# Attention heads: hi/lo packing of the meta key tile, a second PSUM bank for the first head's score tails, and a new order for the start-up stage

A Trainium2 kernel in raw Bass, reviewed for correctness before it was run.

## The reference

~~~python
import jax, jax.numpy as jnp
from jax import lax
import numpy as np
D_MODEL = 1024
BATCH = 1
SEQ = 1024
DEPTH = 1
N_META = 16
EPS = 1e-6
MLA_HEADS = 8
Q_LORA_RANK = 384
KV_LORA_RANK = 256
QK_NOPE_DIM = 128
QK_ROPE_DIM = 64
V_HEAD_DIM = 128
MLA_WIDTH = MLA_HEADS * V_HEAD_DIM
ROPE_THETA = 10000.0
Q_BLOCK = 128
HGRN_KEY_DIM = 128
HGRN_HEADS = D_MODEL // HGRN_KEY_DIM
HGRN_VAL_DIM = D_MODEL // HGRN_HEADS
HGRN_K_WIDTH = HGRN_HEADS * HGRN_KEY_DIM
HGRN_V_WIDTH = HGRN_HEADS * HGRN_VAL_DIM
CHUNK = 64
SUB_CHUNK = 16
N_SUB = CHUNK // SUB_CHUNK
HGRN_PAD = CHUNK - N_META
D_FF = -(-8 * D_MODEL // (3 * 256)) * 256
IN_SIZES = [Q_LORA_RANK, KV_LORA_RANK, QK_ROPE_DIM,
            HGRN_K_WIDTH, HGRN_K_WIDTH, HGRN_K_WIDTH, HGRN_V_WIDTH, HGRN_V_WIDTH,
            D_MODEL, D_MODEL]
IN_WIDTH = int(sum(IN_SIZES))
IN_SPLIT = [int(v) for v in np.cumsum(IN_SIZES)[:-1]]
kernel_name = "hybrid_mla_hgrn2_gated_encoder"
def rms_norm(x, gain):
    xf = x.astype(jnp.float32)
    y = xf * lax.rsqrt(jnp.mean(xf * xf, axis=-1, keepdims=True) + EPS)
    return (y * gain.astype(jnp.float32)).astype(x.dtype)
def rope_tables(length):
    inv = ROPE_THETA ** (-jnp.arange(0, QK_ROPE_DIM, 2, dtype=jnp.float32) / QK_ROPE_DIM)
    ang = jnp.arange(length, dtype=jnp.float32)[:, None] * inv[None, :]
    return jnp.cos(ang), jnp.sin(ang)
def apply_rope(x, cos, sin):
    xf = x.astype(jnp.float32)
    x1, x2 = jnp.split(xf, 2, axis=-1)
    return jnp.concatenate([x1 * cos - x2 * sin, x2 * cos + x1 * sin], axis=-1).astype(x.dtype)
def mla(c_q, c_kv, k_rope_raw, g_cq, g_ckv, w_uq, w_ukv, cos, sin):
    B, L, _ = c_q.shape
    q = (rms_norm(c_q, g_cq) @ w_uq).reshape(B, L, MLA_HEADS, QK_NOPE_DIM + QK_ROPE_DIM)
    q_nope, q_rope = q[..., :QK_NOPE_DIM], q[..., QK_NOPE_DIM:]
    q_rope = apply_rope(q_rope, cos[:, None, :], sin[:, None, :])
    kv = (rms_norm(c_kv, g_ckv) @ w_ukv).reshape(B, L, MLA_HEADS, QK_NOPE_DIM + V_HEAD_DIM)
    k_nope, v = kv[..., :QK_NOPE_DIM], kv[..., QK_NOPE_DIM:]
    k_rope = apply_rope(k_rope_raw, cos, sin)
    scale = (QK_NOPE_DIM + QK_ROPE_DIM) ** -0.5
    def attend(qn, qr):
        s = (jnp.einsum('bqhd,bkhd->bhqk', qn, k_nope)
             + jnp.einsum('bqhr,bkr->bhqk', qr, k_rope)).astype(jnp.float32) * scale
        p = jax.nn.softmax(s, axis=-1).astype(v.dtype)
        return jnp.einsum('bhqk,bkhd->bqhd', p, v)
    o_meta = attend(q_nope[:, :N_META], q_rope[:, :N_META])
    n_blk = (L - N_META) // Q_BLOCK
    def blocks(t):
        return jnp.moveaxis(t[:, N_META:].reshape(B, n_blk, Q_BLOCK, *t.shape[2:]), 1, 0)
    o_real = lax.map(lambda a: attend(a[0], a[1]), (blocks(q_nope), blocks(q_rope)))
    o_real = jnp.moveaxis(o_real, 0, 1).reshape(B, L - N_META, MLA_HEADS, V_HEAD_DIM)
    return jnp.concatenate([o_meta, o_real], axis=1).reshape(B, L, MLA_WIDTH)
def gla_chunkwise(q, k, v, g):
    B, H, T, dk = q.shape
    dv = v.shape[-1]
    n = T // CHUNK
    def chunks(t):
        return jnp.moveaxis(t.reshape(B, H, n, CHUNK, t.shape[-1]), 2, 0)
    valid = (jnp.arange(CHUNK)[None, :] < (jnp.arange(N_SUB)[:, None] + 1) * SUB_CHUNK)[:, :, None]
    causal = jnp.tril(jnp.ones((CHUNK, CHUNK), dtype=bool))
    def step(S, inp):
        q_c, k_c, v_c, g_c = inp
        b = jnp.cumsum(g_c, axis=2)
        bs = b.reshape(B, H, N_SUB, SUB_CHUNK, dk)
        gs = g_c.reshape(B, H, N_SUB, SUB_CHUNK, dk)
        b_ref = bs[:, :, :, 0] - gs[:, :, :, 0]
        q_r = q_c.reshape(B, H, N_SUB, SUB_CHUNK, dk) * jnp.exp(bs - b_ref[:, :, :, None])
        expo = b_ref[:, :, :, None, :] - b[:, :, None, :, :]
        k_r = jnp.where(valid, k_c[:, :, None] * jnp.exp(jnp.where(valid, expo, 0.0)), 0.0)
        a = jnp.einsum('bhitd,bhisd->bhits', q_r, k_r).reshape(B, H, CHUNK, CHUNK)
        a = jnp.where(causal, a, 0.0)
        o = jnp.einsum('bhts,bhsv->bhtv', a, v_c) + jnp.einsum('bhtd,bhdv->bhtv', q_c * jnp.exp(b), S)
        b_last = b[:, :, -1:]
        S = jnp.exp(b_last)[:, :, 0, :, None] * S + jnp.einsum(
            'bhcd,bhcv->bhdv', k_c * jnp.exp(b_last - b), v_c)
        return S, o
    S0 = jnp.zeros((B, H, dk, dv), jnp.float32)
    _, o = lax.scan(step, S0, (chunks(q), chunks(k), chunks(v), chunks(g)))
    return jnp.moveaxis(o, 0, 2).reshape(B, H, T, dv)
def hgrn2(q_raw, f_fwd, f_bwd, i_raw, g_raw, lb, g_norm):
    B, L, _ = q_raw.shape
    pad = ((0, 0), (0, 0), (HGRN_PAD, 0), (0, 0))
    def heads(t, d):
        return jnp.pad(t.reshape(B, L, HGRN_HEADS, d).transpose(0, 2, 1, 3), pad)
    q = heads(jax.nn.silu(q_raw), HGRN_KEY_DIM)
    v = heads(i_raw, HGRN_VAL_DIM)
    def direction(f_logit, lb_d, flip):
        f = lb_d + (1.0 - lb_d) * jax.nn.sigmoid(f_logit.astype(jnp.float32))
        k = heads((1.0 - f).astype(q.dtype), HGRN_KEY_DIM)
        g = heads(jnp.log(f), HGRN_KEY_DIM)
        if flip:
            rev = lambda t: jnp.flip(t, axis=2)
            return rev(gla_chunkwise(rev(q), rev(k), rev(v), rev(g)))
        return gla_chunkwise(q, k, v, g)
    o = direction(f_fwd, lb[0], False) + direction(f_bwd, lb[1], True)
    o = rms_norm(o[:, :, HGRN_PAD:], g_norm)
    o = o.transpose(0, 2, 1, 3).reshape(B, L, HGRN_V_WIDTH).astype(q_raw.dtype)
    return o * jax.nn.silu(g_raw)
def setup_inputs(seed: int = 0) -> dict:
    key = jax.random.key(seed)
    ks = jax.random.split(key, 20)
    f32 = jnp.float32
    nrm = lambda k, shape, fan_in: jax.random.normal(k, shape, f32) * fan_in ** -0.5
    gain = lambda k, shape: 1.0 + 0.02 * jax.random.normal(k, shape, f32)
    return {
        "x": jax.random.normal(ks[0], (BATCH, SEQ, D_MODEL), f32),
        "meta_tokens": jax.random.normal(ks[1], (N_META, D_MODEL), f32),
        "g_mix_pre": gain(ks[2], (DEPTH, D_MODEL)),
        "w_in": nrm(ks[3], (DEPTH, D_MODEL, IN_WIDTH), D_MODEL),
        "g_cq": gain(ks[4], (DEPTH, Q_LORA_RANK)),
        "g_ckv": gain(ks[5], (DEPTH, KV_LORA_RANK)),
        "w_uq": nrm(ks[6], (DEPTH, Q_LORA_RANK, MLA_HEADS * (QK_NOPE_DIM + QK_ROPE_DIM)), Q_LORA_RANK),
        "w_ukv": nrm(ks[7], (DEPTH, KV_LORA_RANK, MLA_HEADS * (QK_NOPE_DIM + V_HEAD_DIM)), KV_LORA_RANK),
        "lb_logits": 0.1 * jax.random.normal(ks[8], (DEPTH + 1, 2, HGRN_K_WIDTH), f32),
        "g_hgrn": gain(ks[9], (DEPTH, HGRN_VAL_DIM)),
        "w_o": nrm(ks[10], (DEPTH, D_MODEL, D_MODEL), D_MODEL),
        "g_mix_post": gain(ks[11], (DEPTH, D_MODEL)),
        "g_ffn_pre": gain(ks[12], (DEPTH, D_MODEL)),
        "w_gate": nrm(ks[13], (DEPTH, D_MODEL, D_FF), D_MODEL),
        "w_up": nrm(ks[14], (DEPTH, D_MODEL, D_FF), D_MODEL),
        "w_down": nrm(ks[15], (DEPTH, D_FF, D_MODEL), D_FF),
        "g_ffn_post": gain(ks[16], (DEPTH, D_MODEL)),
    }
def reference(x, meta_tokens, g_mix_pre, w_in, g_cq, g_ckv, w_uq, w_ukv, lb_logits, g_hgrn,
              w_o, g_mix_post, g_ffn_pre, w_gate, w_up, w_down, g_ffn_post):
    B = x.shape[0]
    meta = jnp.broadcast_to(meta_tokens.astype(x.dtype)[None], (B, N_META, D_MODEL))
    h = jnp.concatenate([meta, x], axis=1)
    L = h.shape[1]
    cos, sin = rope_tables(L)
    lb_all = jnp.cumsum(jax.nn.softmax(lb_logits.astype(jnp.float32), axis=0), axis=0)
    for l in range(DEPTH):
        hn = rms_norm(h, g_mix_pre[l])
        proj = hn @ w_in[l]
        c_q, c_kv, k_rope, hq, hf_fwd, hf_bwd, hi, hg, gate_a, gate_h = jnp.split(proj, IN_SPLIT, axis=-1)
        a = mla(c_q, c_kv, k_rope, g_cq[l], g_ckv[l], w_uq[l], w_ukv[l], cos, sin)
        r = hgrn2(hq, hf_fwd, hf_bwd, hi, hg, lb_all[l], g_hgrn[l])
        mixed = jax.nn.sigmoid(gate_a) * a + jax.nn.sigmoid(gate_h) * r
        h = h + rms_norm(mixed @ w_o[l], g_mix_post[l])
        hn = rms_norm(h, g_ffn_pre[l])
        ff = (jax.nn.silu(hn @ w_gate[l]) * (hn @ w_up[l])) @ w_down[l]
        h = h + rms_norm(ff, g_ffn_post[l])
    return h[:, N_META:]
_drawn_inputs = setup_inputs
def setup_inputs(seed=0):
    import zlib
    import numpy as np
    out = dict(_drawn_inputs(seed))
    spreads = {}
    factors = {'meta_tokens': 2.798,
     'g_cq': 8.0,
     'g_ckv': 8.0,
     'lb_logits': 22.475,
     'g_hgrn': 25.128,
     'g_mix_post': 3.428,
     'g_ffn_pre': 3.474,
     'g_ffn_post': 17.473}
    for name, (base, spread) in spreads.items():
        noise = np.random.default_rng([zlib.crc32(name.encode()), seed]).standard_normal(out[name].shape)
        drawn = base * np.exp(spread * noise) if base else spread * noise
        out[name] = __import__('jax').numpy.asarray(drawn.astype(out[name].dtype))
    for name, factor in factors.items():
        out[name] = (out[name] * factor).astype(out[name].dtype)
    return out
~~~

## The kernel before

This version passed the check below.

Parts that the change does not touch are left out, as marked.

~~~python
from contextlib import ExitStack
import numpy as np
import concourse.bass as bass
from concourse import mybir
F32 = mybir.dt.float32
F32R = mybir.dt.float32r
U32 = mybir.dt.uint32
ACT = mybir.ActivationFunctionType
ALU = mybir.AluOpType
AX = mybir.AxisListType
P = 128
D = 1024
SEQ = 1024
META = 16
L = SEQ + META
ROW = 64
LP = -(-L // ROW) * ROW
RAW = -(-6 * L // ROW) * ROW
EPS = 1e-6
KT = D // P
HEADS = 8
Q_RANK, KV_RANK, ROPE = 384, 256, 64
QT, KVT = Q_RANK // P, KV_RANK // P
SM_SCALE = (P + ROPE) ** -0.5
D_FF = 2816
FT = D_FF // P
CH = 128
NCH = SEQ // CH
SUB = 32
QUARTER = D // 4
HALF = 512
GC = HALF // CH
TT = SEQ // P
CHUNKS2 = [(0, HALF), (HALF, HALF)]
CHUNKS3 = [(0, 384), (384, 384), (768, 272)]
IN_HGRN = ["ff", "fb", "q", "hg", "gh", "ga"]
# ... lines 37 to 57 left out
class Weights:
    def __init__(self, nc, t, sb):
        self.raw = sb("w_raw", [P, 2 * KT * P], F32)
        with ExitStack() as place:
            self.over_hi, self.over_lo = (place.enter_context(nc.sbuf_tensor(f"over_w_{n}", [P, 2 * KT * P], F32))
# ... lines 63 to 76 left out
def normalize_and_values(nc, t, hn_hi, hn_lo, weights):
    with ExitStack() as c:
        def sb(name, shape, dt=F32):
            return c.enter_context(nc.sbuf_tensor(name, shape, dt))
        X = sb("X", [P, KT, L])
# ... lines 82 to 90 left out
        UNITS = TT + 1
        SUMS = UNITS + 3
        token_rs = sb("token_rs", [P, 2 * UNITS])
        BANKS = 7
        bank = [c.enter_context(nc.psum_tensor(f"n_bank{i}", [P, HALF], F32)) for i in range(BANKS)]
        sum_bank = c.enter_context(nc.psum_tensor("n_sums", [P, HALF], F32))
# ... lines 97 to 109 left out
        PIECE = [slice(i * KT // 2, (i + 1) * KT // 2) for i in range(2)]
# ... lines 111 to 357 left out
FWD, BWD = 0, 1
LATENTS = [("ckv", 0), ("cq", 0), ("cq", 1), ("cq", 2), ("ckv", 1), ("kr", 0)]
# ... lines 360 to 367 left out
OF_HEAD = Projections([CHUNKS3 if n == "ff" else CHUNKS2 for n in IN_HGRN], [0, 1, 2, 3] + [0, 1, 2] * 3)
OF_LATENTS = Projections([CHUNKS2 if n == "cq" else CHUNKS3 for n, _ in LATENTS], [0, 1, 2] * 5)
N_PROJ = OF_HEAD.after[-1]
def projections(p):
    return OF_LATENTS if p.j is None and p.base == HEADS else OF_HEAD
PE_STEPS = [(36, "turn", 0), (38, "turn", 1), (39, "updates", 0), (40, "turn", 2), (42, "updates", 1),
# ... lines 374 to 376 left out
ACT_STEPS = [("weight", 1), ("sigmoids", 0), ("chunk", 0), ("chunk", 1), ("weight", 2), ("ends_exp", 0),
# ... lines 378 to 382 left out
DVE_STEPS = [("weight", 1), ("queries", 0), ("keys", 0), ("gates", 0), ("sums", 0), ("ends_subtract", 0),
# ... lines 384 to 393 left out
def hgrn_heads(nc, t, hn_hi, hn_lo, weights):
    with ExitStack() as c:
        def sb(name, shape, dt=F32):
            return c.enter_context(nc.sbuf_tensor(name, shape, dt))
# ... lines 398 to 402 left out
        FACTORS = 6 * HALF
# ... lines 404 to 408 left out
        with ExitStack() as place:
            square_hi, square_lo = (place.enter_context(nc.sbuf_tensor(f"o_square_{x}", [P, HALF], F32R))
# ... lines 411 to 420 left out
        bank = [c.enter_context(nc.psum_tensor(f"h_bank{i}", [P, HALF], F32)) for i in range(8)]
        ends_bank, in_bank, o_bank, u_bank = bank[4:8]
        def signal(name, per):
            return Signal(t.sem(name), per)
        proj_done, proj_copied = signal("proj_done", N_PROJ), signal("proj_copied", N_PROJ)
# ... lines 426 to 449 left out
        TURNS = [(FWD, 0), (FWD, 1), (BWD, 1), (BWD, 0)]
        GROUPS = [(FWD, 0), (BWD, 0), (FWD, 1), (BWD, 1)]
        STATE_AFTER = [1, 5, 8, 12, 15]
# ... lines 453 to 458 left out
        with nc.Block() as block:
            @block.sync
            def _(sp):
# ... lines 462 to 466 left out
                def both(p, h):
                    for s in range(6):
                        if more(p, s + 1):
                            load(p, s + 1)
                        if h is not None and s == 1:
# ... lines 472 to 475 left out
                            if h.j is None and h.base == 0:
                                for out in t.v_out:
                                    sp.wait_ge(out, 16 * 2 * (TT + 1))
                            sp.dma_start(values[:, 0:TT, :], t.d_v[:, 0:TT, bass.ts(hi, P)]).then_inc(v_in.sem, 16)
                            sp.dma_start(values[0:META, TT, :],
                                         t.d_v[0:META, TT, bass.ts(hi, P)]).then_inc(v_in.sem, 16)
                            sig_done.wait(sp, h, 6)
                            sp.dma_start(dram_head(t.d_ga, hi), raw["ga"][:]).then_inc(ga_out.sem, 16)
# ... lines 484 to 502 left out
            def _(act):
                def sigmoids(h, _):
# ... lines 505 to 512 left out
                    for dd, n in ((FWD, "ff"), (BWD, "fb")):
                        sig_done.wait(act, h, dd + 1)
                        hh = h.index() + dd * HEADS
                        act.activation(sub[dd][:], raw[n][:], ACT.Ln, bias=t.lb[:, bass.ds(hh, 1)],
                                       scale=t.omlb[:, bass.ds(hh, 1)]).then_inc(g_done.sem, 1)
                def ends_act(h, dd):
                    ends_dif.wait(act, h, dd + 1)
                    edge = cum[dd][:, CH - 1:SEQ:CH] if dd == FWD else cum[dd][:, 0:SEQ:CH]
                    act.activation(decay[dd][:], edge, ACT.Exp).then_inc(ends_exp.sem, 1)
                    act.activation(ends[dd], ends[dd], ACT.Exp).then_inc(ends_exp.sem, 1)
                def ends_copy(h, i):
                    ends_turned.wait(act, h, i + 1)
                    if i == 0:
                        act.copy(ends_meta_t, ends_bank[0:META, 0:P]).then_inc(ends_copied.sem, 1)
                        return
                    dd, g = TURNS[i - 1]
                    act.copy(ends_t[dd][:, g * GC:(g + 1) * GC, :],
                             ends_bank[:].rearrange("p (u d) -> p u d", u=GC)).then_inc(ends_copied.sem, 1)
                def factors_act(h, i):
# ... lines 532 to 536 left out
                    act.activation(place(dd, "k32"), sub[dd][:, lo:lo + HALF], ACT.Exp, scale=-1.0)
                    act.activation(place(dd, "q0", g), cum[dd][:, lo:lo + HALF], ACT.Exp).then_inc(fac_exp.sem, 1)
                def norm_square(h, g):
                    o_done.wait(act, h, g + 1)
# ... lines 541 to 544 left out
                    act.activation(square_hi[:], o_bank[:], ACT.Square)
                    act.activation(square[:], o_bank[:], ACT.Square).then_inc(o_squared.sem, 1)
                def norm_rs(h, g):
                    o_summed.wait(act, h, g + 1)
                    act.activation(rs[:], u_bank[:], ACT.Ln, bias=t.gain("eps", 0),
                                   scale=1.0 / P).then_inc(rs_done.sem, 1)
                    rs_done.wait(act, h, 2 * g + 1)
                    act.activation(rs[:], rs[:], ACT.Exp, scale=-0.5).then_inc(rs_done.sem, 1)
                def weight_hi(p, s):
                    w_in[s % 2].wait(act, p, 16 * (s // 2 + 1))
# ... lines 555 to 590 left out
            def _(dve):
                def keys(h, dd):
                    sig_done.wait(dve, h, dd + 1)
                    hh = h.index() + dd * HEADS
                    dve.tensor_scalar(key[dd][:], raw["ff" if dd == FWD else "fb"][:], t.momlb[:, bass.ds(hh, 1)],
                                      t.omlb[:, bass.ds(hh, 1)], ALU.mult, ALU.add).then_inc(key_done.sem, 1)
                def queries(h, _):
                    sig_done.wait(dve, h, 3)
# ... lines 599 to 705 left out
                def output(h, g):
# ... lines 707 to 709 left out
                    else:
                        r_out.wait(dve, h, 32, lag=1)
                    dve.tensor_tensor(r[:], o_bank[:], rs[:], ALU.mult).then_inc(r_done.sem, 1)
                    r_done.wait(dve, h, 2 * g + 1)
                    dve.tensor_tensor(r[:], r[:], gate[:, g * HALF:(g + 1) * HALF], ALU.mult
# ... lines 715 to 734 left out
            def _(pe):
                def turn(h, i):
                    if i == 0:
# ... lines 738 to 740 left out
                        pe.matmul(ends_bank[0:META, 0:P], ends[FWD][:, SEQ:L], t.const("ident"), start=True,
                                  stop=True).then_inc(ends_turned.sem, 1)
                        return
                    dd, g = TURNS[i - 1]
# ... lines 745 to 751 left out
                def updates(h, i):
                    ends_copied.wait(pe, h, i + 1)
                    if i == 0:
                        v_in.wait(pe, h, 32)
                        rs_done.wait(pe, h, 4, lag=1)
                        pe.matmul(u_bank[:, 0:P], ends_meta_t, values[0:META, TT, :], start=True,
                                  stop=True).then_inc(u_done.sem, 1)
                        return
                    dd, g = TURNS[i - 1]
# ... lines 761 to 845 left out
LK = (TT + 1) * P
TAIL = HALF // 2
HEAD = L - TAIL
KEYS = [(0, 384), (384, HEAD - 384), (HEAD, TAIL)]
# ... lines 850 to 852 left out
STAGES = 3
class Latents:
    def __init__(self, t, weights, memory, semaphores):
        def sb(name, shape, dt=F32):
            return memory.enter_context(t.nc.sbuf_tensor(name, shape, dt))
        def signal(name, per):
            return Signal(semaphores.enter_context(t.nc.semaphore(name)), per)
        self.mixed_first = sb("mixed_first", [P, KT, HALF])
        with ExitStack() as place:
            self.mixed_parts = {x: place.enter_context(t.nc.sbuf_tensor(f"mixed_first_{x}", [P, KT, HALF], F32R))
# ... lines 863 to 866 left out
        with ExitStack() as place:
            self.kr["lo"] = place.enter_context(t.nc.sbuf_tensor("kr_lo", [P, LP], F32R))
        self.table = sb("rope_table", [P, LP])[:, 0:L]
        self.turns = [sb(f"turn_table{i}", [P, SEQ]) for i in range(2)]
        self.turns_in = semaphores.enter_context(t.nc.semaphore("turns_in"))
        self.values_out = [semaphores.enter_context(t.nc.semaphore(f"mv_out{i}")) for i in range(STAGES)]
        self.weights = (*(x[0] for x in weights.blocks()),
                        signal("aw_in", 16), signal("aw_hi_done", 1), signal("aw_lo_done", 1))
def latents(nc, t, lat):
    with ExitStack() as c:
        def sb(name, shape, dt=F32):
            return c.enter_context(nc.sbuf_tensor(name, shape, dt))
# ... lines 879 to 883 left out
        TILES = [("ckv", 0), ("ckv", 1), ("cq", 0), ("cq", 1), ("cq", 2)]
# ... lines 885 to 891 left out
        bank = [c.enter_context(nc.psum_tensor(f"l_bank{i}", [P, HALF], F32)) for i in range(8)]
# ... lines 893 to 904 left out
        BY_DVE = [("ckv", 1), ("cq", 2)]
        with nc.Block() as block:
            @block.sync
            def _(sp):
# ... lines 909 to 914 left out
                for n, (half, tile) in enumerate(units):
                    rows = P if tile < TT else META
                    sp.wait_ge(v_copied, n + 1)
                    sp.dma_start(t.d_mv[0:rows, tile, half * HALF:(half + 1) * HALF],
                                 stage[n % STAGES][0:rows, :]).then_inc(v_out[n % STAGES], 16)
            @block.gpsimd
            def _(pool):
# ... lines 922 to 931 left out
            def _(act):
# ... lines 933 to 935 left out
                def rms(n, tiles):
# ... lines 937 to 940 left out
                    act.wait_ge(rs_done[n], len(chunks[n]))
                    act.activation(rs[n][:], rs[n][:], ACT.Exp, scale=-0.5).then_inc(rs_done[n], 1)
                def latent_hi(n, i):
                    act.wait_ge(scaled[n], i + 1)
                    act.activation(hi[n][:, i, 0:width[n]], raw[n, i], ACT.Copy,
                                   scale=t.gain(n, i)).then_inc(hi_done[n], 1)
                def value_copy(u):
                    rows = P if units[u][1] < TT else META
                    act.wait_ge(v_done, u + 1)
                    if u >= STAGES:
                        act.wait_ge(v_out[u % STAGES], 16 * (u // STAGES))
                    act.copy(stage[u % STAGES][0:rows, :], bank[5 + u % 3][0:rows, :]).then_inc(v_copied, 1)
                for x in TILES:
                    if x not in BY_DVE:
# ... lines 955 to 997 left out
            def _(pe):
# ... lines 999 to 1006 left out
                for x, (a, w) in enumerate(KEYS):
                    pe.matmul(bank[x][:, 0:w], t.const("fold"), turned[:, a:a + w], start=True,
                              stop=True).then_inc(folded, 1)
                pe.wait_ge(lo_done["ckv"], KVT)
                pe.wait_ge(padded, 2)
# ... lines 1012 to 1022 left out
def attention_heads(nc, t, weights, lat, used):
    with ExitStack() as c:
        def sb(name, shape, dt=F32):
            return c.enter_context(nc.sbuf_tensor(name, shape, dt))
# ... lines 1027 to 1033 left out
        gate, *rope_parts = weights.halves_of_second()
        q_rope = {(b, i): rope_parts[b][i] for b in range(2) for i in range(2)}
        q_turned = sb("q_turned", [P, HALF])
        k_nope = {(x, i): sb(f"k_nope_{x}{i}", [P, LP], F32R) for x in both_parts for i in range(2)}
        TILES, QS = TT + 1, HALF // P
        LAST = L - P
        META_AT = P - META
        v_raw = t.raw[:, QS * L:QS * L + TILES * P].rearrange("p (k m) -> p k m", k=TILES)
        v = {(x, i): sb(f"v_{x}{i}", [P, TILES, P], F32R) for x in both_parts for i in range(2)}
        q_swapped = t.raw[:, QS * L + TILES * P:QS * L + TILES * P + HALF]
        prob = [t.raw[:, 0:QS * L].rearrange("p (j k) -> p j k", j=QS), sb("prob1", [P, QS, L])]
        RING = 3
        turned_hi = [sb(f"prob_hi{i}", [P, HALF], F32R) for i in range(RING)]
# ... lines 1047 to 1054 left out
        s_bank = [c.enter_context(nc.psum_tensor(f"a_scores{i}", [P, 2 * HALF], F32)) for i in range(2)]
        bank = [c.enter_context(nc.psum_tensor(f"a_bank{i}", [P, HALF], F32)) for i in range(4)]
        tail_bank, turn_bank, o_bank = bank[0], bank[1:3], bank[3]
        first, second = s_bank[0][:, 0:HALF], s_bank[0][:, HALF:2 * HALF]
        K, NOPE, ROPES = (first_w for first_w in (QT, 0, QT + KVT))
        keys_of = [("k", K, KVT, ckv, a, w, out) for (a, w), out in zip(KEYS, (first, first, tail_bank[:]))]
        nope_of = [("nope", NOPE, QT, cq, i * HALF, HALF, second) for i in range(2)]
        PIECES = [keys_of[0], nope_of[0], keys_of[1], keys_of[2], nope_of[1]]
        NP_ = len(PIECES)
        ROPE_PIECE = "rope"
        OF_SEGMENT = ([0, 1, 2, ROPE_PIECE, 3], [ROPE_PIECE, 4])
        ROPE_BANKS = (second, first)
        LATE = {0: turn_bank[0], 1: turn_bank[1]}
        SWAPS = [slice(i * ROPE // 2, (i + 1) * ROPE // 2) for i in range(4)]
        ROWS = [slice(b * ROPE, (b + 1) * ROPE) for b in range(2)]
        def even(p):
            return p is not None and p.base % 2 == 0
        def pair(p):
            return At(p.base // 2, p.j, 1)
        def pieces(p, which):
            return [i for i in OF_SEGMENT[which] if i != ROPE_PIECE or even(p)]
        def begins(p):
            return p.j is None and p.base == 0
        def piece_bank(p, i):
            return LATE[0][:] if begins(p) and i == NP_ - 1 else PIECES[i][-1]
        def rope_bank(p, half):
            return LATE[1][:] if begins(p) and half else ROPE_BANKS[half]
        def after(p):
            return At(p.base + 1, p.j, p.step)
        def width_of(p):
            return KT if even(p) else QT + KVT
        def signal(name, per):
            return Signal(t.sem(name), per)
        cleared = t.sem("attention_cleared")
        v_in, v_hi_done, v_lo_done = signal("av_in", 32), signal("av_hi_done", 1), signal("av_lo_done", 1)
        piece_done, piece_hi, piece_read = (signal(n, NP_) for n in ("a_piece", "a_piece_hi", "a_read"))
        rope_done, rope_raw, rope_cos, rope_swapped = (signal("rope_done", 2), signal("rope_raw", 2),
                                                       signal("rope_cos", 2), signal("rope_swapped", 8))
        rope_added, rope_hi, rope_lo = signal("rope_added", 2), signal("rope_hi", 4), signal("rope_lo", 4)
        head_done, s_done = signal("s_head_done", 2 * QS), signal("s_done", 2 * QS)
        top_done, shift_done = signal("top_done", 4 * QS), signal("shift_done", 2 * QS)
# ... lines 1096 to 1113 left out
        with nc.Block() as block:
            @block.sync
            def _(sp):
                for s in used:
                    sp.sem_clear(s)
                def both(p, h):
                    if p is not None:
                        v_hi_done.wait(sp, p, 1, lag=1)
                        v_lo_done.wait(sp, p, 1, lag=1)
                        if p.j is None and p.base == 0:
                            sp.wait_ge(cleared, 2)
                            for n, out in enumerate(lat.values_out):
                                sp.wait_ge(out, 16 * len(range(n, 2 * (TT + 1), STAGES)))
                        hp = p.index()
                        sp.dma_start(v_raw[:, 0:TT, :], t.d_mv[:, 0:TT, bass.ts(hp, P)]).then_inc(v_in.sem, 16)
                        sp.dma_start(v_raw[META_AT:P, TT, :],
                                     t.d_mv[0:META, TT, bass.ts(hp, P)]).then_inc(v_in.sem, 16)
                    if h is not None:
                        hh = h.index()
                        for i in range(2):
                            mix_done.wait(sp, h, i + 1, lag=1)
                            cols = slice(i * HALF, (i + 1) * HALF)
                            sp.dma_start(gate[i][:], dram_head(t.d_ga, hh)[:, cols]).then_inc(gate_in[i].sem, 16)
# ... lines 1137 to 1148 left out
            def _(pool):
                pool.memset(minus_scale[:], -SM_SCALE).then_inc(cleared, 1)
                pool.wait_ge(cleared, 1)
                pool.memset(v_raw[:, TT, :], 0.0).then_inc(cleared, 1)
                pool.wait_ge(cleared, 2)
                pool.wait_ge(turns_in, 32)
# ... lines 1155 to 1159 left out
                def swap(p, half):
# ... lines 1161 to 1168 left out
                    rope_swapped.wait(pool, pair(p), 4 * half + 4)
                def values(p):
                    par = p.base % 2
                    v_hi_done.wait(pool, p, 1)
                    pool.tensor_tensor(v["lo", par][:], v_raw, v["hi", par][:].bitcast(F32), ALU.subtract
                                       ).then_inc(v_lo_done.sem, 1)
                def both(p, h):
                    for which, (cur, nxt) in enumerate(segments(p, h)):
                        if even(p):
                            if h is not None:
                                mix_done.wait(pool, h, which)
                                swap(p, which)
                            elif which == 0:
                                swap(p, 0)
                                swap(p, 1)
                        if p is not None:
                            if which == 0:
                                values(p)
                            else:
                                weights(p, 2)
                        if cur is not None and (p is not None or cur[1] == 0):
                            x, i = cur
                            gated.wait(pool, x, i + 1)
# ... lines 1192 to 1196 left out
            def _(act):
# ... lines 1198 to 1203 left out
                def piece(p, i):
                    name, _, _, _, a, w, _ = PIECES[i]
                    src = piece_bank(p, i)
                    if name == "k":
                        par = p.base % 2
                        piece_done.wait(act, p, i + 1)
                        s_done.wait(act, p, 0, lag=1)
                        act.copy(k_nope["hi", par][:, key_at(a, w)], src[:, 0:w]).then_inc(piece_hi.sem, 1)
                        return
                    half = a // HALF
# ... lines 1214 to 1216 left out
                def raw_rope(p, half):
# ... lines 1218 to 1220 left out
                    act.copy(q_raw[:], rope_bank(p, half)).then_inc(rope_raw.sem, 1)
                def rope_high(p, half, b):
                    rope_added.wait(act, pair(p), half + 1)
                    s_done.wait(act, p, (half + 1) * QS, lag=2 - b)
                    act.copy(q_rope[b, half][ROWS[b], :], q_turned[ROWS[b], :]).then_inc(rope_hi.sem, 1)
                def values(p):
                    par = p.base % 2
                    v_in.wait(act, p, 32)
                    pv_done.wait(act, p, 0, lag=1)
                    act.copy(v["hi", par][:], v_raw).then_inc(v_hi_done.sem, 1)
                def softmax(nxt, j):
                    x, i = nxt
                    e = i * QS + j
                    shift_done.wait(act, x, e + 1)
                    turn_done.wait(act, x, (i + 1) * TILES, lag=1)
                    act.activation(prob[i][:, j, 0:HEAD], s_bank[j % 2][:, 0:HEAD], ACT.Exp,
                                   bias=shift[i][:, j:j + 1], scale=SM_SCALE, accum_out=sums[i][:, j:j + 1])
                    act.activation(prob[i][:, j, HEAD:L], tail_bank[:, j % 2 * TAIL:(j % 2 + 1) * TAIL], ACT.Exp,
                                   bias=shift[i][:, j:j + 1], scale=SM_SCALE,
                                   accum_out=sums_tail[i][:, j:j + 1]).then_inc(exp_done.sem, 1)
                def high(cur, k):
                    h, i = cur
                    e = i * TILES + k
                    turn_done.wait(act, h, e + 1)
                    pv_done.wait(act, h, e + 1 - RING)
                    act.copy(turned_hi[k % RING][:], turn_bank[k % 2][:]).then_inc(p_hi.sem, 1)
                act.preload_act_table_set("natural_log_exp_and_others")
                def split_high(k):
                    if k == 0:
                        piece_done.wait(act, At(HEADS - 1), NP_)
                    mix_done.wait(act, At(k), 1)
                    act.copy(lat.mixed_parts["hi"][:, k, :], lat.mixed_first[:, k, :]).then_inc(first_hi, 1)
                def segment(cur, nxt, p, which):
                    last = p is None
                    if p is not None:
# ... lines 1256 to 1279 left out
                def begin(p):
# ... lines 1281 to 1283 left out
                    rope_high(p, 0, 0)
                    rope_high(p, 0, 1)
                    raw_rope(p, 1)
                    for j in range(QS):
                        softmax((p, 0), j)
                        if j == 1:
                            values(p)
                        if j == 2:
                            piece(p, NP_ - 1)
                            weights(p, 2)
                    rope_high(p, 1, 0)
                    rope_high(p, 1, 1)
                def both(p, h):
                    if h is None:
                        begin(p)
                        return
                    for which, (cur, nxt) in enumerate(segments(p, h)):
                        segment(cur, nxt, p, which)
                iterations(act, both)
            @block.vector
            def _(dve):
# ... lines 1305 to 1317 left out
                def rope_by_cos(p, half):
                    rope_raw.wait(dve, pair(p), half + 1)
                    rope_lo.wait(dve, pair(p), 2 * half)
                    dve.tensor_tensor(q_turned[:], q_raw[:], turn_table[0][:, half * HALF:(half + 1) * HALF],
                                      ALU.mult).then_inc(rope_cos.sem, 1)
                def rope_add(p, half):
                    rope_swapped.wait(dve, pair(p), 4 * (half + 1))
                    rope_cos.wait(dve, pair(p), half + 1)
                    dve.tensor_tensor(q_turned[:], q_turned[:], q_swapped, ALU.add).then_inc(rope_added.sem, 1)
                def rope_low(p, half, b):
                    rope_hi.wait(dve, pair(p), 2 * half + b + 1)
                    dve.tensor_tensor(q_rope[b, half][ROWS[1 - b], :], q_turned[ROWS[b], :],
# ... lines 1330 to 1336 left out
                                      ).then_inc(top_done.sem, 1)
                def find_shift(nxt, j):
                    x, i = nxt
                    e = i * QS + j
                    col = slice(j, j + 1)
                    s_done.wait(dve, x, e + 1)
                    dve.tensor_reduce(top_tail[i][:, col], tail_bank[:, j % 2 * TAIL:(j % 2 + 1) * TAIL], AX.X, ALU.max
                                      ).then_inc(top_done.sem, 1)
                    top_done.wait(dve, x, 2 * e + 2)
                    dve.scalar_tensor_tensor(out=shift[i][:, col], in0=top[i][:, col], scalar=top_tail[i][:, col],
                                             in1=minus_scale[:], op0=ALU.max, op1=ALU.mult
                                             ).then_inc(shift_done.sem, 1)
                def normalize(nxt, j):
                    x, i = nxt
                    e = i * QS + j
                    col = slice(j, j + 1)
                    exp_done.wait(dve, x, e + 1)
                    dve.tensor_tensor(inv[i][:, col], sums[i][:, col], sums_tail[i][:, col], ALU.add
                                      ).then_inc(sum_done.sem, 1)
                    sum_done.wait(dve, x, e + 1)
                    dve.reciprocal(inv[i][:, col], inv[i][:, col]).then_inc(inv_done.sem, 1)
                    inv_done.wait(dve, x, e + 1)
                    dve.tensor_scalar(prob[i][:, j, :], prob[i][:, j, :], inv[i][:, col], None, ALU.mult
                                      ).then_inc(p_done.sem, 1)
                def low(cur, k):
                    h, i = cur
                    p_hi.wait(dve, h, i * TILES + k + 1)
                    dve.tensor_tensor(turned_lo[k % RING][:], turn_bank[k % 2][:],
                                      turned_hi[k % RING][:].bitcast(F32), ALU.subtract
                                      ).then_inc(p_lo.sem, 1)
                def split_low(k):
                    dve.wait_ge(first_hi, k + 1)
                    dve.tensor_tensor(lat.mixed_parts["lo"][:, k, :], lat.mixed_first[:, k, :],
                                      lat.mixed_parts["hi"][:, k, :].bitcast(F32), ALU.subtract).then_inc(first_lo, 1)
                def segment(cur, nxt, p, which):
                    last = p is None
                    if p is not None:
# ... lines 1374 to 1402 left out
                    if cur is not None:
                        h, i = cur
                        pv_done.wait(dve, h, (i + 1) * TILES)
                        gate_in[i].wait(dve, h, 32)
                        if i:
# ... lines 1408 to 1415 left out
                def begin(p):
# ... lines 1417 to 1424 left out
                        find_top((p, 0), j)
                        find_shift((p, 0), j)
                        if j:
                            normalize((p, 0), j - 1)
                        if j == 2:
                            piece(p, NP_ - 1)
                    normalize((p, 0), QS - 1)
                    rope_add(p, 1)
                    rope_low(p, 1, 0)
                    rope_low(p, 1, 1)
                def both(p, h):
                    if h is None:
                        begin(p)
                        return
                    for which, (cur, nxt) in enumerate(segments(p, h)):
                        segment(cur, nxt, p, which)
                iterations(dve, both)
            @block.tensor
            def _(pe):
                def project(p, i):
                    _, first_w, n, of, a, w, _ = PIECES[i]
                    if i == 0:
                        w_lo_done.wait(pe, p, 1)
                        exp_done.wait(pe, p, QS - 1, lag=1)
                    elif i == 2:
                        piece_read.wait(pe, p, 1)
                    elif i == 3:
                        exp_done.wait(pe, p, QS, lag=1)
                    elif i == 4 and not begins(p):
                        exp_done.wait(pe, p, 2 * QS - 1, lag=1)
                        piece_read.wait(pe, p, 2)
                        if even(p):
# ... lines 1457 to 1464 left out
                def project_rope(p, half):
                    w_lo_done.wait(pe, p, 1)
                    if not begins(p):
                        if half:
                            exp_done.wait(pe, p, 2 * QS - 1, lag=1)
                        piece_read.wait(pe, p, 3 if half else 2)
                    out, cols = rope_bank(p, half), slice(half * HALF, (half + 1) * HALF)
# ... lines 1472 to 1488 left out
                def score_head(nxt, j, p):
                    x, i = nxt
                    exp_done.wait(pe, x, i * QS + j - 1)
                    if j == 0:
                        if i == 0:
# ... lines 1494 to 1509 left out
                        rope_lo.wait(pe, pair(x), 2 * i + x.base % 2 + 1)
                    for part in parts:
                        last = rope_terms(nxt, j, *part)
                    last.then_inc(head_done.sem, 1)
                def score_tail(nxt, j, p):
                    x, i = nxt
                    exp_done.wait(pe, x, i * QS + j)
                    if j == 0 and p is not None:
                        piece_read.wait(pe, p, 4)
                    part = (tail_bank[:, j % 2 * TAIL:(j % 2 + 1) * TAIL], HEAD, TAIL)
                    nope_terms(nxt, j, *part)
                    rope_terms(nxt, j, *part).then_inc(s_done.sem, 1)
                def turn(cur, k):
                    h, i = cur
                    p_lo.wait(pe, h, i * TILES + k - 1)
                    if begins(h) and i == 0 and k < 2:
                        piece_read.wait(pe, h, NP_)
# ... lines 1527 to 1534 left out
                def multiply(cur, k, p=None):
                    h, i = cur
                    par = h.base % 2
                    if k == 0:
                        v_lo_done.wait(pe, h, 1)
                        gated.wait(pe, h, i)
                    p_lo.wait(pe, h, i * TILES + k + 1)
                    three(pe, o_bank[:], v["hi", par][:, k, :], v["lo", par][:, k, :],
                          turned_hi[k % RING][:], turned_lo[k % RING][:], k == 0,
                          k == TILES - 1).then_inc(pv_done.sem, 1)
                def segment(cur, nxt, p, which):
                    if p is not None:
                        for i in pieces(p, which):
                            if i == ROPE_PIECE:
                                project_rope(p, which)
                            else:
# ... lines 1551 to 1590 left out
def output_and_ffn(nc, t, weights, mixed_first, mixed_out, last_mixed, last_rec):
    with ExitStack() as c:
        def sb(name, shape, dt=F32):
            return c.enter_context(nc.sbuf_tensor(name, shape, dt))
        def shared(*tensors):
            with ExitStack() as place:
                return [place.enter_context(nc.sbuf_tensor(n, shape, dt)) for n, shape, dt in tensors]
        MP_ = KT // 2
        DIRECT = 4
        PAIRS = (FT - DIRECT) // 2
        MATS = 2 * PAIRS
        LAST_PAIR = FT - 2
        AHEAD = 5
        PRODUCTS = 7
# ... lines 1605 to 1623 left out
        bank = [c.enter_context(nc.psum_tensor(f"f_bank{i}", [P, HALF], F32)) for i in range(8)]
# ... lines 1625 to 1671 left out
        OUT_BLOCKS = 2 * KT
        TILES = 2 * DIRECT
        DOWN = OUT_BLOCKS + 2 * TILES
        BLOCKS = DOWN + 6 * KT
# ... lines 1676 to 1698 left out
        BY_POOL, BY_PE = [0, 2], [1, 3, 5, 6]
        last_added = {x: sem(f"result_added_by_{x}") for x in ("dve", "pool", "act")}
        result_banks, in_bank = bank[2:6], sem("result_in_bank")
        LAST_OF_BLOCK = (KT - 1, 2 * KT - 1, FT - 1)
        GROUPS = [range(4 * g, min(4 * g + 4, FT)) for g in range(6)]
# ... lines 1704 to 1721 left out
        with nc.Block() as block:
# ... lines 1723 to 1892 left out
            def _(act):
# ... lines 1894 to 1902 left out
                def inverse_rms_of(dst, src, summed_, used, done, s):
# ... lines 1904 to 1907 left out
                    act.wait_ge(done, 2 * s + 1)
                    act.activation(dst[:], dst[:], ACT.Exp, scale=-0.5).then_inc(done, 1)
                def o_inverse_rms(s):
                    inverse_rms_of(rs, out_sum_bank, o_summed, o_scaled, o_rs, s)
# ... lines 1912 to 1916 left out
                def projected(b):
# ... lines 1918 to 1920 left out
                    if b >= 2:
                        before = b - 2
                        act.wait_ge(o_added, before // KT * (KT - 1) + max(before % KT, 1))
                    act.activation(square[b % 2], bank[b % 2][:], ACT.Square).then_inc(o_squared, 1)
                def square_h(m):
# ... lines 1926 to 1993 left out
                def inverse_rms(s):
# ... lines 1995 to 1999 left out
                    act.wait_ge(rs_done, 2 * s + 1)
                    act.activation(rs_bank[:], rs_bank[:], ACT.Exp, scale=-0.5).then_inc(rs_done, 1)
                act.preload_act_table_set("natural_log_exp_and_others")
                weight_hi(1)
# ... lines 2004 to 2514 left out
class Shared:
    def __init__(self, nc, ctx):
        self.nc, self.sems, self.taken = nc, ctx, []
    def sem(self, name):
        handle = self.sems.enter_context(self.nc.semaphore(name))
# ... lines 2520 to 2527 left out
GAIN_WIDTHS = [("mix_pre", KT), ("cq", QT), ("ckv", KVT), ("hgrn", 1), ("mix_post", KT), ("ffn_pre", KT),
# ... lines 2529 to 2533 left out
N_GAINS = _at
CONSTS = [("ones", P), ("ident", P), ("fold", P), ("mask_one_way", P), ("mask_other_way", P)]
N_CONSTS = P * len(CONSTS)
# ... lines 2537 to 2547 left out
def bass_hybrid_encoder_layer(nc, d, out):
    with ExitStack() as ctx:
# ... lines 2550 to 2552 left out
        t.d_v = nc.dram_tensor("values", (P, TT + 1, D), F32, kind="Internal").ap()
        t.d_mv = nc.dram_tensor("attention_values", (P, TT + 1, D), F32, kind="Internal").ap()
        t.d_mixed = nc.dram_tensor("mixed", (HEADS, P, HALF), F32, kind="Internal").ap()
        t.d_h2 = nc.dram_tensor("h2", (P, KT, SEQ), F32, kind="Internal").ap()
        t.d_hidden = nc.dram_tensor("hidden", (2, P, FT, HALF), F32, kind="Internal").ap()
        t.out = out
        t.d_ga = nc.dram_tensor("gate_out", (HEADS, P, SEQ), F32, kind="Internal").ap()
        t.d_r = nc.dram_tensor("hgrn_out", (HEADS, P, SEQ), F32, kind="Internal").ap()
        t.consts = ctx.enter_context(nc.sbuf_tensor("consts", [P, N_CONSTS], F32))
        t.gains = ctx.enter_context(nc.sbuf_tensor("gains", [P, N_GAINS], F32))
        t.lb = ctx.enter_context(nc.sbuf_tensor("lb", [P, 2 * HEADS], F32))
        t.omlb = ctx.enter_context(nc.sbuf_tensor("one_minus_lb", [P, 2 * HEADS], F32))
        t.momlb = ctx.enter_context(nc.sbuf_tensor("minus_one_minus_lb", [P, 2 * HEADS], F32))
        ctx.enter_context(nc.sbuf_tensor("to_row", [P, 40], F32))
        weights = Weights(nc, t, lambda name, shape, dt: ctx.enter_context(nc.sbuf_tensor(name, shape, dt)))
        with nc.sbuf_tensor("raw", [P, RAW], F32) as raw:
            t.raw = raw
            with nc.sbuf_tensor("hn_hi", [P, KT, LP], F32R) as hi, nc.sbuf_tensor("hn_lo", [P, KT, LP], F32R) as lo, \
                    nc.sbuf_tensor("values_h", [P, TT + 1, P], F32) as t.values_h:
# ... lines 2572 to 2627 left out
def kernel(**inputs):
# ... lines 2629 to 2632 left out
    d = {k[3:]: nc.dram_tensor(k, v.shape, mybir.dt.from_np(v.dtype), kind="ExternalInput").ap()
         for k, v in arrays.items()}
    out = nc.dram_tensor("out", (P, KT, SEQ), F32, kind="ExternalOutput").ap()
# ... lines 2636 to 2639 left out
~~~

## The change

The ninth key tile contributes only 16 meta keys, so the low part of its transposed probabilities goes into unused rows of the high tile, and the meta values are loaded a second time against those rows. Two matmuls then replace three for that tile, and the DVE and ACT splits touch 32 rows in place of 128. For the first head, odd score tails go to the still idle `o_bank`, so TensorE can run one step further ahead of the softmax. The start-up stage also moves the next head's weights and the second rope half forward, and the value split to its end.

~~~diff
--- before.py
+++ after.py
@@ -1036,9 +1036,10 @@
         q_turned = sb("q_turned", [P, HALF])
         k_nope = {(x, i): sb(f"k_nope_{x}{i}", [P, LP], F32R) for x in both_parts for i in range(2)}
         TILES, QS = TT + 1, HALF // P
         LAST = L - P
-        META_AT = P - META
+        TURNED, LOWS = slice(P - 2 * META, P), slice(P - 4 * META, P - 2 * META)
+        META_ROWS = [slice(rows.stop - META, rows.stop) for rows in (TURNED, LOWS)]
         v_raw = t.raw[:, QS * L:QS * L + TILES * P].rearrange("p (k m) -> p k m", k=TILES)
         v = {(x, i): sb(f"v_{x}{i}", [P, TILES, P], F32R) for x in both_parts for i in range(2)}
         q_swapped = t.raw[:, QS * L + TILES * P:QS * L + TILES * P + HALF]
         prob = [t.raw[:, 0:QS * L].rearrange("p (j k) -> p j k", j=QS), sb("prob1", [P, QS, L])]
@@ -1078,16 +1079,20 @@
         def piece_bank(p, i):
             return LATE[0][:] if begins(p) and i == NP_ - 1 else PIECES[i][-1]
         def rope_bank(p, half):
             return LATE[1][:] if begins(p) and half else ROPE_BANKS[half]
+        def tail_of(x, i, j):
+            if begins(x) and i == 0 and j % 2:
+                return o_bank[:, 0:TAIL]
+            return tail_bank[:, j % 2 * TAIL:(j % 2 + 1) * TAIL]
         def after(p):
             return At(p.base + 1, p.j, p.step)
         def width_of(p):
             return KT if even(p) else QT + KVT
         def signal(name, per):
             return Signal(t.sem(name), per)
         cleared = t.sem("attention_cleared")
-        v_in, v_hi_done, v_lo_done = signal("av_in", 32), signal("av_hi_done", 1), signal("av_lo_done", 1)
+        v_in, v_hi_done, v_lo_done = signal("av_in", 48), signal("av_hi_done", 1), signal("av_lo_done", 1)
         piece_done, piece_hi, piece_read = (signal(n, NP_) for n in ("a_piece", "a_piece_hi", "a_read"))
         rope_done, rope_raw, rope_cos, rope_swapped = (signal("rope_done", 2), signal("rope_raw", 2),
                                                        signal("rope_cos", 2), signal("rope_swapped", 8))
         rope_added, rope_hi, rope_lo = signal("rope_added", 2), signal("rope_hi", 4), signal("rope_lo", 4)
@@ -1125,10 +1130,11 @@
                             for n, out in enumerate(lat.values_out):
                                 sp.wait_ge(out, 16 * len(range(n, 2 * (TT + 1), STAGES)))
                         hp = p.index()
                         sp.dma_start(v_raw[:, 0:TT, :], t.d_mv[:, 0:TT, bass.ts(hp, P)]).then_inc(v_in.sem, 16)
-                        sp.dma_start(v_raw[META_AT:P, TT, :],
-                                     t.d_mv[0:META, TT, bass.ts(hp, P)]).then_inc(v_in.sem, 16)
+                        for rows in META_ROWS:
+                            sp.dma_start(v_raw[rows, TT, :], t.d_mv[0:META, TT, bass.ts(hp, P)]
+                                         ).then_inc(v_in.sem, 16)
                     if h is not None:
                         hh = h.index()
                         for i in range(2):
                             mix_done.wait(sp, h, i + 1, lag=1)
@@ -1181,9 +1187,9 @@
                             elif which == 0:
                                 swap(p, 0)
                                 swap(p, 1)
                         if p is not None:
-                            if which == 0:
+                            if (which == 0) == (h is not None):
                                 values(p)
                             else:
                                 weights(p, 2)
                         if cur is not None and (p is not None or cur[1] == 0):
@@ -1224,9 +1230,9 @@
                     s_done.wait(act, p, (half + 1) * QS, lag=2 - b)
                     act.copy(q_rope[b, half][ROWS[b], :], q_turned[ROWS[b], :]).then_inc(rope_hi.sem, 1)
                 def values(p):
                     par = p.base % 2
-                    v_in.wait(act, p, 32)
+                    v_in.wait(act, p, 48)
                     pv_done.wait(act, p, 0, lag=1)
                     act.copy(v["hi", par][:], v_raw).then_inc(v_hi_done.sem, 1)
                 def softmax(nxt, j):
                     x, i = nxt
@@ -1234,17 +1240,18 @@
                     shift_done.wait(act, x, e + 1)
                     turn_done.wait(act, x, (i + 1) * TILES, lag=1)
                     act.activation(prob[i][:, j, 0:HEAD], s_bank[j % 2][:, 0:HEAD], ACT.Exp,
                                    bias=shift[i][:, j:j + 1], scale=SM_SCALE, accum_out=sums[i][:, j:j + 1])
-                    act.activation(prob[i][:, j, HEAD:L], tail_bank[:, j % 2 * TAIL:(j % 2 + 1) * TAIL], ACT.Exp,
+                    act.activation(prob[i][:, j, HEAD:L], tail_of(x, i, j), ACT.Exp,
                                    bias=shift[i][:, j:j + 1], scale=SM_SCALE,
                                    accum_out=sums_tail[i][:, j:j + 1]).then_inc(exp_done.sem, 1)
                 def high(cur, k):
                     h, i = cur
                     e = i * TILES + k
                     turn_done.wait(act, h, e + 1)
                     pv_done.wait(act, h, e + 1 - RING)
-                    act.copy(turned_hi[k % RING][:], turn_bank[k % 2][:]).then_inc(p_hi.sem, 1)
+                    rows = TURNED if k == TT else slice(0, P)
+                    act.copy(turned_hi[k % RING][rows, :], turn_bank[k % 2][rows, :]).then_inc(p_hi.sem, 1)
                 act.preload_act_table_set("natural_log_exp_and_others")
                 def split_high(k):
                     if k == 0:
                         piece_done.wait(act, At(HEADS - 1), NP_)
@@ -1286,14 +1293,14 @@
                     raw_rope(p, 1)
                     for j in range(QS):
                         softmax((p, 0), j)
                         if j == 1:
-                            values(p)
-                        if j == 2:
                             piece(p, NP_ - 1)
                             weights(p, 2)
-                    rope_high(p, 1, 0)
-                    rope_high(p, 1, 1)
+                        if j == 2:
+                            rope_high(p, 1, 0)
+                            rope_high(p, 1, 1)
+                    values(p)
                 def both(p, h):
                     if h is None:
                         begin(p)
                         return
@@ -1339,9 +1346,9 @@
                     x, i = nxt
                     e = i * QS + j
                     col = slice(j, j + 1)
                     s_done.wait(dve, x, e + 1)
-                    dve.tensor_reduce(top_tail[i][:, col], tail_bank[:, j % 2 * TAIL:(j % 2 + 1) * TAIL], AX.X, ALU.max
+                    dve.tensor_reduce(top_tail[i][:, col], tail_of(x, i, j), AX.X, ALU.max
                                       ).then_inc(top_done.sem, 1)
                     top_done.wait(dve, x, 2 * e + 2)
                     dve.scalar_tensor_tensor(out=shift[i][:, col], in0=top[i][:, col], scalar=top_tail[i][:, col],
                                              in1=minus_scale[:], op0=ALU.max, op1=ALU.mult
@@ -1360,11 +1367,13 @@
                                       ).then_inc(p_done.sem, 1)
                 def low(cur, k):
                     h, i = cur
                     p_hi.wait(dve, h, i * TILES + k + 1)
-                    dve.tensor_tensor(turned_lo[k % RING][:], turn_bank[k % 2][:],
-                                      turned_hi[k % RING][:].bitcast(F32), ALU.subtract
-                                      ).then_inc(p_lo.sem, 1)
+                    rows, out = slice(0, P), turned_lo[k % RING][:]
+                    if k == TT:
+                        rows, out = TURNED, turned_hi[k % RING][LOWS, :]
+                    dve.tensor_tensor(out, turn_bank[k % 2][rows, :], turned_hi[k % RING][rows, :].bitcast(F32),
+                                      ALU.subtract).then_inc(p_lo.sem, 1)
                 def split_low(k):
                     dve.wait_ge(first_hi, k + 1)
                     dve.tensor_tensor(lat.mixed_parts["lo"][:, k, :], lat.mixed_first[:, k, :],
                                       lat.mixed_parts["hi"][:, k, :].bitcast(F32), ALU.subtract).then_inc(first_lo, 1)
@@ -1427,12 +1436,13 @@
                         if j:
                             normalize((p, 0), j - 1)
                         if j == 2:
                             piece(p, NP_ - 1)
+                            rope_add(p, 1)
+                        if j == 3:
+                            rope_low(p, 1, 0)
+                            rope_low(p, 1, 1)
                     normalize((p, 0), QS - 1)
-                    rope_add(p, 1)
-                    rope_low(p, 1, 0)
-                    rope_low(p, 1, 1)
                 def both(p, h):
                     if h is None:
                         begin(p)
                         return
@@ -1512,12 +1522,12 @@
                         last = rope_terms(nxt, j, *part)
                     last.then_inc(head_done.sem, 1)
                 def score_tail(nxt, j, p):
                     x, i = nxt
-                    exp_done.wait(pe, x, i * QS + j)
+                    exp_done.wait(pe, x, j - 1 if begins(x) and i == 0 else i * QS + j)
                     if j == 0 and p is not None:
                         piece_read.wait(pe, p, 4)
-                    part = (tail_bank[:, j % 2 * TAIL:(j % 2 + 1) * TAIL], HEAD, TAIL)
+                    part = (tail_of(x, i, j), HEAD, TAIL)
                     nope_terms(nxt, j, *part)
                     rope_terms(nxt, j, *part).then_inc(s_done.sem, 1)
                 def turn(cur, k):
                     h, i = cur
@@ -1537,12 +1547,18 @@
                     par = h.base % 2
                     if k == 0:
                         v_lo_done.wait(pe, h, 1)
                         gated.wait(pe, h, i)
+                        if begins(h) and i == 0:
+                            exp_done.wait(pe, h, QS)
                     p_lo.wait(pe, h, i * TILES + k + 1)
+                    if k == TT:
+                        pe.matmul(o_bank[:], v["hi", par][:, k, :], turned_hi[k % RING][:], start=False, stop=False)
+                        pe.matmul(o_bank[:], v["lo", par][:, k, :], turned_hi[k % RING][:], start=False, stop=True
+                                  ).then_inc(pv_done.sem, 1)
+                        return
                     three(pe, o_bank[:], v["hi", par][:, k, :], v["lo", par][:, k, :],
-                          turned_hi[k % RING][:], turned_lo[k % RING][:], k == 0,
-                          k == TILES - 1).then_inc(pv_done.sem, 1)
+                          turned_hi[k % RING][:], turned_lo[k % RING][:], k == 0, False).then_inc(pv_done.sem, 1)
                 def segment(cur, nxt, p, which):
                     if p is not None:
                         for i in pieces(p, which):
                             if i == ROPE_PIECE:
~~~

## The check

The check is the build for the chip, then a run in the instruction-level simulator with its race detector on. The run must end, and the outputs must be finite and agree with the reference within bounds. The ways it can end:

A. it passes
B. a data race: two accesses to the same memory (SBUF, PSUM or DRAM) that nothing orders, a PSUM bank conflict among them
C. a semaphore race: a wait that different increments can meet, or an increment or clear that is not ordered with a wait and can change what the wait sees
D. deadlock or hang: instructions wait on each other for ever, whether the build finds the cycle, the simulator stops, or the run times out
E. NaN or inf turns up in an output or on the way
F. wrong values: finite, but they differ from the reference by more than the check allows
G. a read of memory that was never written or still holds another tile's data, or an access out of bounds
H. the build refuses the kernel: no space, an operand or instruction that the hardware rules do not allow, or a check of the builder such as low-precision accumulation
I. the chip stops the program with an error

## The review, before the run

**Row arithmetic of the packed tile.** `TURNED` is rows 96–127, `LOWS` is 64–95, and `META_ROWS` is 112–127 and 80–95. `low` writes the residual of row r to row r-32, so the residual of meta row 112+i lands at 80+i, where the same meta value i was loaded. The two matmuls give v_hi·(hi+lo) + v_lo·(hi+lo), which is the old sum plus a tiny lo·lo term. Rows 64–79 and 96–111 hold nonzero data but meet zero values from `pool.memset(v_raw[:, TT, :], 0.0)`. No DMA writes those rows.

**Stale rows 0–63.** Slot 8 % 3 = 2 was filled in full at k = 2 and k = 5. The rows are therefore written and finite, and they multiply zeros. There is no NaN and no unwritten read.

**Ring order.** `high` for e = 8 waits for `pv_done` ≥ 6, so the k = 5 multiply has ended. DVE's new write into `turned_hi` follows `p_hi`, so it inherits that wait. The next ACT write of slot 2 (e = 11) waits for `pv_done` ≥ 9. That count covers the packed tile, because its increment sits on the second matmul. `turned_lo[2]` is neither written nor read at k = 8.

**Operand rules.** The DVE inputs both start at partition 96 (one PSUM, one SBUF) and the output at 64, with 32 rows. `rope_low` already shifts partitions this way. Both outputs stay F32R. DMA to row 80 is plain.

**Accumulation.** `three(..., k == 0, False)` leaves the group open for k = 0–7. The packed tile uses `start=False` and stops on its last matmul.

**`v_in`.** Three DMAs of 16 give 48, and both the period and the ACT wait are 48. Reload of `v_raw` still waits for `v_hi_done` and `v_lo_done`.

**`tail_of`.** For the first head with i = 0, even j uses `tail_bank` and odd j uses `o_bank`. `score_tail(j)` waits for `exp_done` ≥ j-1, so softmax j-2, the last reader of that bank, has ended. The DVE read of j-2 precedes it through `shift_done`. DVE reading tail j+1 beside ACT reading tail j now touches two different banks. PE, DVE and ACT all call the same function. At j = 0 the wait is -1, as `score_head` already passes.

Later, (h,1) returns to `tail_bank` after `exp_done` ≥ 4. The first PV matmul on `o_bank` waits for `exp_done` ≥ QS, which `p_lo` already implies.

**Start-up order.**
- ACT now runs softmax 0 and 1, piece 4, weights, softmax 2, `rope_high` twice, softmax 3, then `values`.
- DVE at j = 2 runs `find_shift(2)`, `normalize(1)`, piece 4 and `rope_add`. Its needs are `exp_done` 2 and ACT's piece 4, both earlier on ACT.
- `rope_high` needs that `rope_add`, which needs Pool's `swap(p, 1)`. Pool runs both swaps first.
- `rope_low` at j = 3 follows `find_shift(3)`, so softmax 3 is not held up.
- Piece 4 still precedes turns 0 and 1 through `piece_read` NP_.

**Pool.** `(which == 0) == (h is not None)` gives weights then values at start-up, which matches ACT, and values then weights afterwards. PE needs `v_lo_done` only at the first multiply, after start-up.

**Least trusted place.** This is `weights(p, 2)` ahead of `values(p)`. If SP issued head 1's weight load only after `v_hi_done.wait(sp, p, 1, lag=1)` for p = 1, ACT would wait for a load that waits for ACT. The SP lines holding that load are not shown. The helpers `after(p)` and `width_of` suggest that each iteration loads its successor's weights, which puts the load before that wait. Head 0's weight signals come from the latents stage, which fits. A leftover use of the removed `META_AT` is the other unseen risk, and its only shown use was replaced.

Chances: A 87%, B 3%, C 1%, D 4%, E 1%, F 2%, G 1%, H 1%, I 0%.

Forecast: A.

## The result

The version passed the check. It also gave the right result on a Trainium2 chip.

## Which parts matter

Each of these was run through the same check:

- the change without its part at lines 1246 to 1295 (from `act.copy(turned_hi[k % RING][:], turn_bank[k % 2][:]).then_inc(p_hi.se`) of the kernel before: passed the check
- the change without its part at lines 1431 to 1544 (from `normalize((p, 0), QS - 1)`) of the kernel before: read memory that it had not written, or went out of bounds ("RuntimeError: Attempt to read data for psum tensor a_bank3 (id: 30) accessed memory that's potentially conflicting with /   - l_bank7 (line 892, ")

## Why

**Why it holds**

**The second bank for score tails.** For the first head and i = 0, `tail_of` returns `o_bank[:, 0:TAIL]` for odd j. The TensorE writer (`part = (tail_of(x, i, j), HEAD, TAIL)`), the DVE maximum and the ACT exponential all take the address from that one function.

The run without the part at lines 1431 to 1544 shows what a mismatch does. There PE kept writing odd tails into `tail_bank` while DVE and ACT read `o_bank`, and the check stopped with a read of `a_bank3` conflicting with `l_bank7`. `a_bank3` is `bank[3]`, which is `o_bank`, the last of eight banks, and `l_bank7` is the last of the eight in the previous stage. The first such read in the order that the waits give is `find_shift` at j = 1, since softmax 1 waits for its `shift_done`. The message as shown names no instruction.

**Reuse of the two tail banks.** PE waits for `exp_done` ≥ j-1, so softmaxes 0 to j-2 have ended before tail j is written. The last ACT reader of that bank is softmax j-2. The DVE read of tail j-2 precedes that softmax through `shift_done`. For i = 0, `score_head` waits for the same count (`exp_done.wait(pe, x, i * QS + j - 1)`). If head j comes before tail j on PE, that wait already gives this order; the PE calls are not shown.

**Handing `o_bank` to the product.** Tails 1 and 3 of the first head are read until softmax 3 ends. The first product waits on `exp_done.wait(pe, h, QS)`. Whether that wait is needed beside `p_lo` is not settled. The run without it failed for the other reason.

**The packed meta tile.** `low` writes rows 96–127 of the residual to rows 64–95. Meta residuals therefore land on rows 80–95, where the second copy of the meta values was loaded. The other rows of that value tile are zero from `pool.memset(v_raw[:, TT, :], 0.0)`. Slot 8 % 3 = 2 was filled over all rows at k = 2, so rows 0–63 are finite.

The wait `pv_done.wait(act, h, e + 1 - RING)` keeps ACT off the slot until tile 5 is multiplied, and `p_hi` passes that order on to DVE. With `low` left at `turned_lo`, rows 80–95 would hold other finite data against nonzero values and the sums would be wrong (not run).

**Rows of the high copy.** The run without lines 1246 to 1295 copies all 128 rows and keeps the old ACT start-up order, and it passes. DVE overwrites rows 64–95 after `p_hi` in either case. The narrower copy is thus not needed for correctness.

**Three DMAs per head.** Each adds 16, so 48 is both the signal's period and the ACT wait. A wait left at 32 could be met before all three have landed (not run).

**Start-up order.** On ACT, `rope_high` for half 1 now stands before softmax 3. It needs DVE's `rope_add(p, 1)`, which moved to j = 2, ahead of `normalize((p, 0), QS - 1)`. With the old DVE order and the new ACT order, ACT would wait in `rope_high` for `rope_add`. DVE would wait in the last `normalize` for softmax 3, which stands later on ACT. The second run had this mix too but stopped on the bank read, so the deadlock itself was not seen. The opposite mix, old ACT order with new DVE and Pool order, is the first run, and it passed.

**Not settled:** the two runs each remove several edits at once, so neither isolates the packed tile or the early weights.

## On a chip

This version was also run on a Trainium2 chip and gave the right result, so that question is closed for that run. In general, a simulator pass leaves open real timing between engines. The Trainium skill's PSUM page says two engines on one bank and quadrant at once raise an error rather than being arbitrated, which is why the alternation of tail banks depends on its waits.

## The review in hindsight

The forecast was right. The step that decided it was following `tail_of` through all its users: "PE, DVE and ACT all call the same function." The run that put PE's side back, among other edits, shows that the readers need this agreement. With it went the count that `exp_done` ≥ j-1 covers "softmax j-2, the last reader of that bank".

The row arithmetic for the packed tile and the ring count at e = 8 and e = 11 are also sound.

The place named as least trusted, `weights(p, 2)` ahead of `values(p)`, proved harmless. The full version ends with the new order, and the run with ACT's old order ends too, even though Pool then does weights first while ACT does values first. The review left this open because the load lines were not in view, and priced it at a few percent.

It walked the ACT and DVE start-up orders together and saw that `rope_high` "needs that `rope_add`". It could have added that the ACT move depends on the DVE move: the ACT move alone would close a cycle with the last `normalize`, while the DVE move ran without it.

## What to carry to other kernels

When a buffer gets a second home under a condition, check that the writer and every reader take the address from the same expression. In the run here where only the writer kept the old bank, the readers hit a bank still holding the previous stage's data. Then count the reuse wait afresh, since the last reader of a bank that alternates is two trips back. When steps move within one engine's order, walk each partner engine's order beside it: one mix of old and new order ran here, but by the code the opposite mix would wait in a circle.
